# A change to a kernel

A Trainium2 kernel in Tile. Each change is traced through the code before it is run; then its result is given, and at the end why.

## The inputs

From the reference program:

~~~python
D_MODEL = 1024
BATCH = 1
SEQ = 512
DEPTH = 1
DEC_BATCH = 8
DEC_SEQ = 4
PAST_LEN = 4096
PAGE_SIZE = 128
CONV_CH = 512
CONV_WIDTH = 31
N_SLOTS = 8
HEAD_DIM = 64
ATT_WIDTH = N_SLOTS * HEAD_DIM
WINDOWS = (128, 512, 2048)
DILATIONS = (1, 4, 16)
N_GROUPS = 3
SPAN = 128
BLOCK = 128
D_FF = -(-8 * D_MODEL // (3 * 256)) * 256
DN_ALPHA = (2 * DEPTH) ** 0.25
DN_BETA = (8 * DEPTH) ** -0.25
LN_EPS = 1e-5
QKV_OFF = 2 * CONV_CH
GATE_OFF = QKV_OFF + 3 * N_GROUPS * ATT_WIDTH
IN_WIDTH = GATE_OFF + 2 * D_MODEL
kernel_name = 'dilated_conformer_hybrid_step'
_first_inputs = setup_inputs
_narrow_inputs = setup_inputs
~~~

The reference program's inputs, by name, type and shape:

~~~text
x_prompt: float32 [1, 512, 1024]
x_sample: float32 [8, 4, 1024]
c_prompt: float32 [1, 1024]
c_sample: float32 [8, 1024]
cache_kv_g0: float32 [1, 8, 128, 2, 8, 64]
cache_kv_g1: float32 [1, 8, 512, 2, 8, 64]
cache_kv_g2: float32 [1, 8, 2048, 2, 8, 64]
state_conv: float32 [1, 8, 30, 512]
w_ada: float32 [1, 1024, 6144]
b_ada: float32 [1, 6144]
w_in: float32 [1, 1024, 7680]
b_in: float32 [1, 7680]
w_dw: float32 [1, 31, 512]
b_dw: float32 [1, 512]
conv_ln_g: float32 [1, 512]
conv_ln_b: float32 [1, 512]
w_pc: float32 [1, 512, 1024]
b_pc: float32 [1, 1024]
w_pa: float32 [1, 512, 1024]
b_pa: float32 [1, 1024]
w_out: float32 [1, 1024, 1024]
b_out: float32 [1, 1024]
ln1_g: float32 [1, 1024]
ln1_b: float32 [1, 1024]
w_gate: float32 [1, 1024, 2816]
w_up: float32 [1, 1024, 2816]
w_down: float32 [1, 2816, 1024]
ln2_g: float32 [1, 1024]
ln2_b: float32 [1, 1024]
~~~

## The kernel

This version passes the check below. Parts that the changes do not touch are left out, as marked.

~~~python
from contextlib import ExitStack
import concourse.bass as bass
import concourse.tile as tile
from concourse import mybir
from concourse._compat import with_exitstack
F32 = mybir.dt.float32
F32R = mybir.dt.float32r
AF = mybir.ActivationFunctionType
ALU = mybir.AluOpType
PSUM = bass.MemoryType.PSUM
DRAM = bass.MemoryType.DRAM
AX = mybir.AxisListType
D = 1024
NT = 544
NP = 512
NS = 32
HC = 272
NB = 8
NH = 8
CW = 31
FF_CHUNKS = ((0, 8), (8, 15), (15, 22))
ALPHA = 2.0 ** 0.25
EPS = 1e-5
BIG = 1e32
WR_BUFS = 4
DM = 7
XP = 3
LN1_CUTS = (1, 4)
QKV_ORDER = (7, 8, 6, 1, 4, 2, 5, 0, 3)
SLOPES = [2.0 ** -(h + 1) for h in range(NH)]
GDIL = (1, 4, 16)
GWIN = (128, 512, 2048)
VEC = {}
# ... lines 34 to 40 left out
NVEC = _o
CST = {}
# ... lines 43 to 46 left out
NCST = _o
@with_exitstack
def hybrid_step_kernel(ctx: ExitStack, tc: tile.TileContext, I, O):
    nc = tc.nc
    pe, act, dve, pool, sp = nc.tensor, nc.scalar, nc.vector, nc.gpsimd, nc.sync
    const = ctx.enter_context(tc.tile_pool(name="const", bufs=1))
    wrp = ctx.enter_context(tc.tile_pool(name="wr", bufs=WR_BUFS))
    whp = ctx.enter_context(tc.tile_pool(name="wh", bufs=3))
    wlp = ctx.enter_context(tc.tile_pool(name="wl", bufs=3))
    big = ctx.enter_context(tc.tile_pool(name="big", bufs=1))
    tmp = ctx.enter_context(tc.tile_pool(name="tmp", bufs=2))
    tmp4 = ctx.enter_context(tc.tile_pool(name="tmp4", bufs=4))
    one = ctx.enter_context(tc.tile_pool(name="one", bufs=1))
    dram = ctx.enter_context(tc.tile_pool(name="dram", bufs=2, space=DRAM))
    pmm = ctx.enter_context(tc.tile_pool(name="pmm", bufs=4, space=PSUM))
    ps_s = ctx.enter_context(tc.tile_pool(name="ps_s", bufs=2, space=PSUM))
    ps_t = ctx.enter_context(tc.tile_pool(name="ps_t", bufs=1, space=PSUM))
    ps_o = ctx.enter_context(tc.tile_pool(name="ps_o", bufs=1, space=PSUM))
    ctx.enter_context(tc.manual_schedule(engines={mybir.EngineType.PE, mybir.EngineType.Activation, mybir.EngineType.DVE, mybir.EngineType.Pool}))
    vec = const.tile([128, NVEC], F32, name="vec")
    cst = const.tile([128, NCST], F32, name="cst")
    modT = const.tile([128, 6, 8, 9], F32, name="modT")
    ones = const.tile([128, 128], F32, name="ones")
    epst = const.tile([128, 2], F32, name="epst")
    qb = const.tile([128, 60], F32, name="qb")
    xbb = const.tile([128, 8], F32, name="xbb")
    smp = const.tile([128, 4, 6 * NS], F32, name="smp")
    smv = const.tile([128, 4, NB, 32], F32, name="smv")
    def V(name, j=0, n=1):
        o, _ = VEC[name]
        return vec[:, o + j:o + j + n]
    def C(name):
        o, w = CST[name]
        return cst[:, o:o + w]
    def big_tile(i, shape, dt, name):
        return big.tile(shape, dt, tag=f"L{i}", name=name)
    stream = []
    done = []
    pos = {"load": 0, "prep": 0, "use": 0, "free": 0}
    PLOOK = 3
    raws, preps = {}, {}
    flags = set()
    res = {}
    gu_at = {}
    def add_w(src, nk=8, kind=None):
        stream.append((src, nk, kind))
        done.append(False)
    def load_more(limit=10 ** 6):
        while pos["free"] < len(stream) and done[pos["free"]]:
            pos["free"] += 1
        while pos["load"] < min(pos["free"] + WR_BUFS, len(stream), limit):
            src, nk, _ = stream[pos["load"]]
            t = wrp.tile([128, 8, 128], F32, tag="wr", name="wr")
            sp.dma_start(out=t[:, :nk], in_=src)
            raws[pos["load"]] = t
            pos["load"] += 1
    def prep_to(n):
        while pos["prep"] < min(n, len(stream)):
            i = pos["prep"]
            _, nk, kind = stream[i]
            if (kind is not None and kind[0] not in flags) or i not in raws:
                return
            raw = raws.pop(i)[:, :nk]
            if kind is None:
                hv = whp.tile([128, 8, 128], F32R, tag="wh", name="wh")[:, :nk]
                lv = wlp.tile([128, 8, 128], F32R, tag="wl", name="wl")[:, :nk]
            else:
                hv, lv = (ap[:, kind[2], :nk] for ap in res[kind[1]])
            act.copy(out=hv, in_=raw)
            dve.tensor_tensor(out=lv, in0=raw, in1=hv.bitcast(F32), op=ALU.subtract)
            preps[i] = (hv, lv)
            done[i] = True
            load_more()
            pos["prep"] += 1
    def w_next(look=PLOOK):
        i = pos["use"]
        prep_to(i + look)
        pos["use"] = i + 1
        return preps.pop(i)
# ... lines 126 to 136 left out
    for j, (k0, k1) in enumerate(FF_CHUNKS):
        for i in range(2 * k0, 2 * k1):
            gu_at[i] = len(stream)
            add_w(I["w_gu"][i], 8, ("gu", f"gu{i - 3}", 0) if 3 <= i < 5 else ("winograd",) if 6 <= i < 42 else None)
        for m in range(8):
            add_w(I["w_down"][m, :, k0:k1, :], k1 - k0, None if j < 2 else (f"wd{m // 4}", f"wd{m // 4}", m % 4))
    bg = []
    def tick():
        for g in list(bg):
            if next(g, "end") == "end":
                bg.remove(g)
# ... lines 148 to 160 left out
    def copies(n):
        cp_acc[0] += n
        while cp_acc[0] >= 1.0 and cp_pieces:
            cp_acc[0] -= 1.0
            o, i = cp_pieces.pop(0)
            act.dma_start(out=o, in_=i)
    def mm_group(w, A, nk, halves=(0, 1)):
        hi, lo = w
        ps = {h: pmm.tile([128, 512], F32, tag="mm", name="mm") for h in halves}
        for k in range(nk):
            for h in halves:
                pe.matmul(ps[h][:, :HC], lhsT=hi[:, k], rhs=A[h][:, 0, k], start=(k == 0), stop=False)
                pe.matmul(ps[h][:, :HC], lhsT=hi[:, k], rhs=A[h][:, 1, k], start=False, stop=False)
            for h in halves:
                pe.matmul(ps[h][:, :HC], lhsT=lo[:, k], rhs=A[h][:, 0, k], start=False, stop=(k == nk - 1))
            if len(halves) == 2 and nk > 4 and k == nk // 2 - 1:
                tick()
        return ps
    ct = const.tile([128, 8, 9], F32, name="ct")
    csg = tmp.tile([128, HC], F32, tag="ln", name="csg")[:, :72].rearrange("p (k b) -> p k b", k=8)
    cpad = const.tile([128, 8, 32], F32, name="cpad")
# ... lines 182 to 204 left out
    def samp(ap):
        return ap.rearrange("p k (b t) -> p k b t", t=4)
    def bc(ap):
        return ap.unsqueeze(3).to_broadcast([128, ap.shape[1], 8, 4])
    def split_rows(src, A, k, a, n):
        act.copy(out=A[:, 0, k, a:a + n], in_=src)
        dve.tensor_tensor(out=A[:, 1, k, a:a + n], in0=src, in1=A[:, 0, k, a:a + n].bitcast(F32), op=ALU.subtract)
    def split_samp(src, A, ks=slice(0, 8)):
        act.copy(out=A[:, 0, ks, 240:], in_=src)
        dve.tensor_tensor(out=A[:, 1, ks, 240:], in0=src, in1=A[:, 0, ks, 240:].bitcast(F32), op=ALU.subtract)
    U = [big_tile(h, [128, 2, 8, HC], F32R, f"u{h}") for h in range(2)]
    def ada_mm(g):
        ps = ps_o.tile([128, 128], F32, tag="o", name="adaps")
        for k in range(8):
            for j in range(4):
                pe.matmul(ps[32 * j:32 * j + 32, :], lhsT=cpad[:, k], rhs=ga[g][:, k, 128 * j:128 * j + 128],
                          start=(k == 0), stop=(k == 7))
        return ps
    def make_u(g, ps):
        ms = tmp.tile([128, 128], F32, tag="PT", name="modsb")
        act.copy(out=ms, in_=ps)
        pt = ps_t.tile([128, 4, 32], F32, tag="t", name="modt")
# ... lines 227 to 232 left out
        for k in (2 * g, 2 * g + 1):
            u32 = tmp4.tile([128, NP], F32, tag="P", name="u32")
# ... lines 235 to 240 left out
        us = tmp.tile([128, 2, NS], F32, tag="w", name="us")
# ... lines 242 to 244 left out
    NE = 3
    early = [[(pmm if m < 2 else ps_s).tile([128, 512], F32, tag="mm" if m < 2 else "s", name="mm") for _ in range(2)] for m in range(NE)]
    ew = []
    def early_mm(g):
        for m in range(NE):
            hi, lo = ew[m]
            for k in (2 * g, 2 * g + 1):
                for h in range(2):
                    o = early[m][h][:, :HC]
                    pe.matmul(o, lhsT=hi[:, k], rhs=U[h][:, 0, k], start=(k == 0), stop=False)
                    pe.matmul(o, lhsT=hi[:, k], rhs=U[h][:, 1, k], start=False, stop=False)
                for h in range(2):
                    pe.matmul(early[m][h][:, :HC], lhsT=lo[:, k], rhs=U[h][:, 0, k], start=False, stop=(k == 7))
# ... lines 258 to 277 left out
    def ada_load(c):
        t = big_tile(aslots[c], [128, 2, 2048], F32, f"gb{c}")
        pool.dma_start(out=t, in_=I["w_ada12"][c])
        abox[c] = t
    def ada_gen():
        for r in (1, 2):
            ps = ps_o.tile([128, 512], F32, tag="o", name="adaps2")
# ... lines 285 to 301 left out
            ms = tmp4.tile([128, 512], F32, tag="P", name="modsb2")
            act.copy(out=ms, in_=ps)
            yield
            pt = ps_t.tile([128, 4, 128], F32, tag="t", name="modt2")
# ... lines 306 to 325 left out
    def glu_evict(m, ps):
        i, which = m // 2, m % 2
        bias = V("b_in", m)
        if which == 0:
            sgs[i] = tmp.tile([128, NT], F32, tag="w", name="sg")
# ... lines 331 to 351 left out
    def ln_core(z, nk, scratch, width, wait):
        acc = tmp.tile([128, HC], F32, tag="ln", name="lnacc")
        dve.tensor_reduce(out=acc, in_=z.rearrange("p k n -> p n k"), axis=AX.X, op=ALU.add)
        for _ in range(wait):
            yield
        ps = ps_o.tile([128, 512], F32, tag="o", name="lnps")
# ... lines 358 to 363 left out
        acc2 = tmp.tile([128, HC], F32, tag="ln", name="lnacc2")
        dve.tensor_reduce(out=acc2, in_=scratch.rearrange("p k n -> p n k"), axis=AX.X, op=ALU.add)
        for _ in range(wait):
            yield
        ps2 = ps_o.tile([128, 512], F32, tag="o", name="lnps2")
        pe.matmul(ps2[:, :HC], lhsT=ones, rhs=acc2, start=True, stop=True)
        sd = tmp.tile([128, HC], F32, tag="ln", name="lnsd")
# ... lines 371 to 374 left out
    def conv_gen():
# ... lines 376 to 395 left out
        Y = big_tile(2, [128, 2, 2, 4, HC], F32R, "yconv")
        for h in range(2):
            hs = slice(h * HC, (h + 1) * HC)
            sd = yield from ln_core(y[:, :, hs], 4, scr[:, :, hs], 512.0, wait=2)
            yield
            pool.tensor_tensor(out=y[:, :, hs], in0=y[:, :, hs], in1=sd.unsqueeze(1).to_broadcast([128, 4, HC]), op=ALU.mult)
# ... lines 402 to 414 left out
    def attn_gen(hp, qk, gap=3, hook=None, late=None):
        vT = one.tile([128, 1536], F32, tag="vT", name="vT").rearrange("p (g i c) -> p g i c", g=3, i=4)
        for g in range(3):
            pt = (ps_t if g == 0 else ps_s).tile([128, 512], F32, tag="t" if g == 0 else "s", name="vtp")
# ... lines 419 to 422 left out
        st = tmp.tile([128, 2, 4, 2, 2], F32, tag="st", name="st")
        P, PT, osb = {}, {}, []
        def scores(s):
# ... lines 426 to 428 left out
            Ss = [ps_s.tile([128, 512], F32, tag="s", name="S") for _ in range(2)]
# ... lines 430 to 435 left out
            for hh in range(2):
                S = Ss[hh]
                p = tmp4.tile([128, 512], F32, tag="P", name="P")
# ... lines 439 to 452 left out
        def flip(s, hh):
            p = P.pop((s, hh))
            pt = ps_t.tile([128, 512], F32, tag="t", name="pt")
            for j in (0, 1, 2, 3) if s else (0, 1, 3):
                pe.transpose(pt[:, j * 128:(j + 1) * 128], p[:, j * 128:(j + 1) * 128], ident)
            q = tmp.tile([128, 512], F32, tag="PT", name="PT")
            if s:
                act.copy(out=q, in_=pt)
            else:
                act.copy(out=q[:, :256], in_=pt[:, :256])
                act.copy(out=q[:, 384:], in_=pt[:, 384:])
            PT[s, hh] = q
        def values(s):
            if not osb:
                osb.append(one.tile([128, 2, NP], F32, tag="osb", name="osb"))
            pt = [PT.pop((s, hh)) for hh in range(2)]
            o = ps_o.tile([128, 2, 128], F32, tag="o", name="o")
# ... lines 470 to 496 left out
    def combine_gen(hp, st, osb):
        dx = dram.tile([NP, 4], F32, tag="dx", name="dx")
        stn = tmp.tile([128, 4, 2, 2], F32, tag="stn", name="stn")
        sp.dma_start(out=dx.rearrange("(j r) v -> j (r v)", r=4), in_=st[:, 0].rearrange("p r h v -> p (r h v)"))
        sp.dma_start(out=stn.rearrange("p k h v -> p k (h v)"), in_=dx.rearrange("(k p) v -> p k v", p=128))
        for _ in range(3 if hp == 2 else 4):
# ... lines 503 to 505 left out
        f = tmp.tile([128, 4, 4, 2], F32, tag="f", name="f")
# ... lines 507 to 518 left out
        for kd in range(2):
            fx.append(tmp.tile([128, 4, 2, 64], F32, tag="w", name="fx"))
# ... lines 521 to 525 left out
        for _ in range(2):
            yield
        if not att:
            ATT = big_tile(4, [128, 2, 2, 4, HC], F32R, "att")
            att.extend([ATT[:, 0], ATT[:, 1]])
        F = []
        for kd in range(2):
            fb = ps_s.tile([128, 512], F32, tag="s", name="fb")
# ... lines 534 to 546 left out
    def attn_chain():
        while chain or not idle[0]:
            if chain:
                yield from chain.pop(0)
            else:
                yield
# ... lines 553 to 590 left out
    for _ in ada12:
# ... lines 592 to 596 left out
    def load_k(b):
        KT = big_tile(5, [128, 9, 4, 132], F32, "KT")
        for g in range(3):
            sp.dma_start(out=KT[:, 3 * g:3 * g + 3], in_=I["kt"][b, :, 3 * g:3 * g + 3])
        live["k", b] = KT
    def load_v(b):
        VV = big_tile(6, [128, 9, 512], F32, "VV")
        for g in range(3):
            sp.dma_start(out=VV[:, 3 * g:3 * g + 3], in_=I["vv"][b, :, 3 * g:3 * g + 3])
        live["v", b] = VV
    def at(ap, off, dims):
        return bass.AP(ap.tensor, ap.offset + off, [list(ap.ap[0])] + [list(d) for d in dims])
    def decode_gen():
        qt = [tmp4.tile([128, 512], F32, tag="P", name="qbk") for _ in range(2)]
        pd = [tmp4.tile([128, 512], F32, tag="P", name="pd") for _ in range(2)]
        for q in qt:
            pool.memset(q[:, :312], 0.0)
        def scores(b):
# ... lines 615 to 625 left out
            S = ps_s.tile([128, 396], F32, tag="s", name="Sd")
# ... lines 627 to 632 left out
            sd = tmp.tile([128, 2], F32, tag="sd", name="sdd")
# ... lines 634 to 642 left out
        def flip(b):
            p, PTd, b0 = pd[b % 2], ptd[b % 2], 32 * (b % 4)
            pt = ps_t.tile([128, 512], F32, tag="t", name="ptd")
            for g in range(3):
                pe.transpose(pt[:, g * 128:(g + 1) * 128], p[:, g * 132:g * 132 + 128], ident)
            pe.transpose(pt[0:b0 + 12, 384:512], p[:, 396 - b0:408], ident)
            act.copy(out=PTd[:, 256:384], in_=pt[:, :128])
            for g in range(2):
                act.copy(out=at(PTd, 128 * g, ((8, 4), (4, 2), (33, 4))), in_=at(pt, 128 + 128 * g, ((32, 4), (4, 2), (1, 4))))
            act.copy(out=PTd[b0:b0 + 12, 384:], in_=pt[b0:b0 + 12, 384:])
        def values(b):
            VV, PTd, b0 = live.pop(("v", b)), ptd[b % 2], 32 * (b % 4)
            o = ps_o.tile([128, 128], F32, tag="o", name="od")
# ... lines 656 to 668 left out
        def collect(b):
            ob = qt[b % 2][:, 320:448]
            pa = ps_t.tile([128, 4, 4], F32, tag="t", name="pa")
            for hh in range(2):
                pe.matmul(pa[64 * hh:64 * hh + 64], lhsT=ob[:, 64 * hh:64 * hh + 64], rhs=C("sel")[:, 16 * hh:16 * hh + 16],
                          start=True, stop=True)
            dve.tensor_copy(out=as32[:, :, 4 * b:4 * b + 4], in_=pa)
        scores(0)
        yield
        dbuf = one.tile([128, 1536], F32, tag="vT", name="dbuf")
        Vn = dbuf[:, :1024].rearrange("p (a n) -> p a n", a=2)
        as32 = dbuf[:, 1024:1152].rearrange("p (c n) -> p c n", c=4)
        for a in range(2):
            vps = ps_t.tile([128, 512], F32, tag="t", name="vps")
# ... lines 683 to 686 left out
        ptd = [tmp.tile([128, 512], F32, tag="PT", name="PTd") for _ in range(2)]
# ... lines 688 to 703 left out
        act.copy(out=att[1][:, 0, :, 240:], in_=as32)
# ... lines 705 to 708 left out
    while conv in bg:
        tick()
    Y = box["Y"]
# ... lines 712 to 722 left out
    GA = big_tile(2, [128, 8, NT], F32, "ga")
# ... lines 724 to 732 left out
    M = [big_tile(5 + h, [128, 2, 8, HC], F32R, f"mrg{h}") for h in range(2)]
    late = []
    G9 = const.tile([128, 8, 9], F32, name="G9")
    B9 = const.tile([128, 8, 9], F32, name="B9")
    agb = const.tile([128, 2, 8], F32, name="agb")
# ... lines 738 to 744 left out
    def merge_split(m, mg, h):
        act.copy(out=M[h][:, 0, m], in_=mg[:, h * HC:(h + 1) * HC])
        dve.tensor_tensor(out=M[h][:, 1, m], in0=mg[:, h * HC:(h + 1) * HC], in1=M[h][:, 0, m].bitcast(F32), op=ALU.subtract)
    for m in range(8):
        ps = mm_group(w_next(), att, 4)
        mg = tmp.tile([128, NT], F32, tag="w", name="mg")
# ... lines 751 to 772 left out
    def bt(ap):
        return ap.rearrange("p (b t) -> p b t", t=4)
    u2 = {}
    class Stats:
        def __init__(self, h, eng):
            self.h, self.eng = h, eng
        def zt(self, k, n=1):
            hs = slice(self.h * HC, (self.h + 1) * HC)
            return z[:, k, hs] if n == 1 else z[:, k:k + n, hs]
        def square(self, k):
            sq = tmp4.tile([128, 512], F32, tag="P", name="lnsq")[:, :HC]
            act.activation(out=sq, in_=self.zt(k), func=AF.Square)
            return sq
        def shift(self, k):
            c = self.c[:, :HC].unsqueeze(1).to_broadcast([128, 2, HC])
            dve.scalar_tensor_tensor(out=self.zt(k, 2), in0=c, scalar=-1.0 / 256, in1=self.zt(k, 2), op0=ALU.mult, op1=ALU.add)
        def add(self, k):
            self.eng.tensor_tensor(out=self.s, in0=self.s, in1=self.zt(k), op=ALU.add)
            pool.tensor_tensor(out=self.q, in0=self.q, in1=self.square(k), op=ALU.add)
        def feed(self, m):
            if m == 1:
                self.s = tmp.tile([128, 512], F32, tag="PT", name="lns")[:, :HC]
                dve.tensor_tensor(out=self.s, in0=self.zt(0), in1=self.zt(1), op=ALU.add)
            elif m == 3:
                self.c = ps_o.tile([128, 512], F32, tag="o", name="lnc")
# ... lines 798 to 800 left out
            elif m == 4:
# ... lines 802 to 804 left out
                self.q = tmp.tile([128, 512], F32, tag="PT", name="lnq")[:, :HC]
# ... lines 806 to 813 left out
        def finish(self, tail, pairs=(0, 2)):
            if tail:
                pq = ps_t.tile([128, 512], F32, tag="t", name="lnps2")
                pd = ps_o.tile([128, 512], F32, tag="o", name="lnps")
# ... lines 818 to 823 left out
            else:
                self.add(7)
                yield
                pq = ps_t.tile([128, 512], F32, tag="t", name="lnps2")
                pd = ps_o.tile([128, 512], F32, tag="o", name="lnps")
                pe.matmul(pd[:, :HC], lhsT=ones, rhs=self.s, start=True, stop=True)
                pe.matmul(pq[:, :HC], lhsT=ones, rhs=self.q, start=True, stop=True)
            nd = tmp.tile([128, HC], F32, tag="ln", name="lnnd")
            sd = tmp.tile([128, HC], F32, tag="ln", name="lnsd")
# ... lines 833 to 843 left out
    TF = []
    def f32(ap):
        return ap.bitcast(F32)
    def ln1_gen(h, stats):
        sd = yield from stats.finish(False, (0, 2) if h else ())
        A = big_tile(5 + h, [128, 2, 8, HC], F32R, f"u2{h}")
        n1 = HC if h == 0 else 240
        a = {}
        def low(k):
            dve.tensor_tensor(out=A[:, 1, k], in0=a.pop(k), in1=A[:, 0, k].bitcast(F32), op=ALU.subtract)
        for k in range(8):
            zk = stats.zt(k)
            dve.tensor_tensor(out=zk, in0=zk, in1=sd, op=ALU.mult)
            ak = a[k] = tmp4.tile([128, 512], F32, tag="P", name="u2a")[:, :HC] if h == 0 else TF[0][:, 2 + k // 4, k % 4]
            act.activation(out=ak[:, :n1], in_=zk[:, :n1], func=AF.Identity, scale=G9[:, k, 0:1], bias=B9[:, k, 0:1])
            if h == 1:
                pool.tensor_tensor(out=bt(ak[:, 240:]), in0=bt(zk[:, 240:]), in1=G9[:, k, 1:9].unsqueeze(2).to_broadcast([128, 8, 4]), op=ALU.mult)
                pool.tensor_tensor(out=bt(ak[:, 240:]), in0=bt(ak[:, 240:]), in1=B9[:, k, 1:9].unsqueeze(2).to_broadcast([128, 8, 4]), op=ALU.add)
            act.copy(out=A[:, 0, k], in_=ak)
            if k - 1 in a:
                low(k - 1)
            if k == 7 or (h == 0 and k in LN1_CUTS):
                low(k)
                if k < 7:
                    yield
        u2[h] = A
        if h == 0:
            for k in range(8):
                if k % 2 == 0:
                    yield
                zk = stats.zt(k)
                act.activation(out=zk, in_=zk, func=AF.Identity, scale=agb[:, 0, k:k + 1], bias=agb[:, 1, k:k + 1])
    wo = []
    for h in range(2):
        stats = Stats(h, dve)
        for m in range(8):
# ... lines 880 to 891 left out
            if h == 1:
                a = tmp.tile([128, NS], F32, tag="w", name="zsa")
# ... lines 894 to 900 left out
            if h == 1 and m == 3:
                TF.append(big_tile(0, [128, 4, 4, HC], F32, "tf"))
                for i in range(2):
                    pool.tensor_tensor(out=TF[0][:, i], in0=f32(u2[0][:, 0, 4 * i:4 * i + 4]),
                                       in1=f32(u2[0][:, 1, 4 * i:4 * i + 4]), op=ALU.add)
        while bg:
            tick()
        bg.append(ln1_gen(h, stats))
        tick()
    def gu_evict(pg, pu, Hs, fi):
        hs = list(pg)
        sg = {}
        for h in hs:
            sg[h] = tmp.tile([128, HC], F32, tag="w", name="sgf")
            act.activation(out=sg[h], in_=pg[h][:, :HC], func=AF.Sigmoid)
        for h in hs:
            dve.tensor_tensor(out=sg[h], in0=sg[h], in1=pg[h][:, :HC], op=ALU.mult)
        for h in hs:
            dve.tensor_tensor(out=sg[h], in0=sg[h], in1=pu[h][:, :HC], op=ALU.mult)
        for h in hs:
            act.copy(out=Hs[h][:, 0, fi], in_=sg[h])
        for h in hs:
            dve.tensor_tensor(out=Hs[h][:, 1, fi], in0=sg[h], in1=Hs[h][:, 0, fi].bitcast(F32), op=ALU.subtract)
    def down_evict(ps, m, h):
        n1 = HC if h == 0 else 240
        zz = z[:, m, h * HC:(h + 1) * HC]
        dve.scalar_tensor_tensor(out=zz[:, :n1], in0=ps[:, :n1], scalar=modT[:, 5, m, 0:1], in1=zz[:, :n1], op0=ALU.mult, op1=ALU.add)
        if h == 1:
            a = tmp.tile([128, NS], F32, tag="w", name="da")
            dve.tensor_tensor(out=bt(a), in0=bt(ps[:, 240:HC]), in1=modT[:, 5, m, 1:9].unsqueeze(2).to_broadcast([128, 8, 4]), op=ALU.mult)
            dve.tensor_tensor(out=zz[:, 240:], in0=zz[:, 240:], in1=a, op=ALU.add)
# ... lines 932 to 944 left out
    UNITS = ("A11", "S1", "S2", "S3", "A12", "A22", "S4")
    LEAD = 5
    rw, place, los, sums, T, own = {}, {}, [], {}, {}, {}
    def rhs_of(n):
        return T[n] if n in T else {"A11": u2[0][:, :, 0:4], "A12": u2[0][:, :, 4:8], "S4": u2[1][:, :, 4:8]}[n]
    def raw_of(f):
        if f not in rw:
            i = gu_at[2 * f]
            rw[f] = (raws.pop(i), raws.pop(i + 1))
        return rw[f]
    def add_up(f, n):
        g, u = raw_of(f)
        o = sums[f, n] = own["SS"][:, len(sums) % 3]
        x, y, op = {
            "S1": lambda: (u[:, 0:4], u[:, 4:8], ALU.add),
            "S2": lambda: (sums[f, "S1"], g[:, 0:4], ALU.subtract),
            "S3": lambda: (g[:, 0:4], u[:, 0:4], ALU.subtract),
            "S4": lambda: (g[:, 4:8], sums[f, "S2"], ALU.subtract),
        }[n]()
        pool.tensor_tensor(out=o, in0=x, in1=y, op=op)
    def src_of(f, n):
        g, u = raw_of(f)
        return {"A11": g[:, 0:4], "A12": g[:, 4:8], "A22": u[:, 4:8]}[n] if n[0] == "A" else sums[f, n]
    def unit_low():
        if los:
            f, j = los.pop(0)
            hi, lo = place[f, j]
            dve.tensor_tensor(out=lo, in0=src_of(f, UNITS[j]), in1=f32(hi), op=ALU.subtract)
            if UNITS[j] == "A22":
                assert (f, "S4") in sums
                i = gu_at[2 * f]
                done[i] = done[i + 1] = True
                load_more()
                assert pos["prep"] == i
                pos["prep"] = i + 2
    def unit_high(f, j):
        if UNITS[j] == "S4":
            at = (own["S4"][:, 0], own["S4"][:, 1])
        else:
            if j // 2 not in ring:
                ring[j // 2] = (whp.tile([128, 8, 128], F32R, tag="wh", name="wh"), wlp.tile([128, 8, 128], F32R, tag="wl", name="wl"))
            at = tuple(t[:, 4 * (j % 2):4 * (j % 2) + 4] for t in ring[j // 2])
        place[f, j] = at
        act.copy(out=at[0], in_=src_of(f, UNITS[j]))
        los.append((f, j))
    def unit(f, j):
        unit_high(f, j)
        unit_low()
    def product(f, j, ps, first):
        hi, lo = place.pop((f, j))
        B = rhs_of(UNITS[j])
        for k in range(4):
            pe.matmul(ps[:, :HC], lhsT=hi[:, k], rhs=B[:, 0, k], start=(first and k == 0), stop=False, skip_group_check=not first)
            pe.matmul(ps[:, :HC], lhsT=hi[:, k], rhs=B[:, 1, k], start=False, stop=False, skip_group_check=not first)
            pe.matmul(ps[:, :HC], lhsT=lo[:, k], rhs=B[:, 0, k], start=False, stop=(k == 3), skip_group_check=not first)
    def small(pool_, tag):
        return pool_.tile([128, NT if tag == "w" else 512], F32, tag=tag, name="wg")[:, :HC]
    rest = []
    idle_work = []
    def flush():
        while rest:
            rest.pop(0)()
    def seven(f, fi, Hs, coming, hooks):
        X, Zd, Y, Zc = [pmm.tile([128, 512], F32, tag="mm", name="mm") for _ in range(4)]
        s1, U2, C22, C21, C12 = small(tmp, "PT"), small(tmp4, "P"), small(tmp4, "P"), small(tmp, "PT"), small(tmp4, "P")
        sg0, sg1 = small(tmp, "w"), small(tmp, "w")
        def tt(o, a, b, op):
            dve.tensor_tensor(out=o, in0=a, in1=b, op=op)
        def p1():
            act.copy(out=s1, in_=X[:, :HC])
        def p6():
            tt(U2, s1, Y[:, :HC], ALU.add)
        def p7():
            tt(C22, U2, Zc[:, :HC], ALU.add)
            tt(C22, C22, Zd[:, :HC], ALU.add)
        def p2():
            act.activation(out=sg0, in_=X[:, :HC], func=AF.Sigmoid)
            tt(sg0, sg0, X[:, :HC], ALU.mult)
        def p4():
            tt(C21, U2, Zc[:, :HC], ALU.add)
            tt(sg0, sg0, C21, ALU.mult)
            act.copy(out=Hs[0][:, 0, fi], in_=sg0)
        def p3():
            tt(Hs[0][:, 1, fi], sg0, f32(Hs[0][:, 0, fi]), ALU.subtract)
            tt(C12, U2, Zd[:, :HC], ALU.add)
            act.activation(out=sg1, in_=C12, func=AF.Sigmoid)
        def e1():
            tt(sg1, sg1, C12, ALU.mult)
            tt(sg1, sg1, C22, ALU.mult)
            act.copy(out=Hs[1][:, 0, fi], in_=sg1)
        def e2():
            tt(Hs[1][:, 1, fi], sg1, f32(Hs[1][:, 0, fi]), ALU.subtract)
        tgt = (X, Zd, Y, Zc, X, Zc, Zd)
        after = ((), (p1,), (), (p6,), (p7,), (p2,), (p4,))
        for j in range(7):
            product(f, j, tgt[j], j < 4)
            unit_low()
            if j == 0:
                add_up(f, "S4")
                if f + 1 in coming:
                    add_up(f + 1, "S1")
            elif j in (1, 3) and f + 1 in coming:
                add_up(f + 1, ("S2", "S3")[j // 2])
            n = j + LEAD
            if n < 7:
                unit_high(f, n)
            elif f + 1 in coming:
                unit_high(f + 1, n - 7)
            if rest:
                rest.pop(0)()
            for g in after[j]:
                g()
            if j in hooks:
                hooks[j]()
            if idle_work and j > 2:
                idle_work.pop(0)()
        rest.extend((p3, e1, e2))
        pos["use"] += 2
    ring = {}
    for j, (k0, k1) in enumerate(FF_CHUNKS):
        nf = k1 - k0
        H = [big_tile(2 + h, [128, 2, 8, HC], F32R, f"h{j}{h}") for h in range(2)]
        wg = [f for f in range(k0, k1) if 3 <= f < 21]
        if j == 0:
# ... lines 1069 to 1082 left out
            second = [p.tile([128, 512], F32, tag=t, name="mm") for p, t in ((ps_s, "s"), (ps_s, "s"), (ps_t, "t"), (ps_o, "o"))]
            tf, f = TF[0], 3
            TB = big_tile(1, [128, 2, 2, 4, HC], F32R, "tb")
            T["S1"], T["S2"] = TB[:, 0], TB[:, 1]
            t3 = one.tile([128, 4, HC], F32, tag="vT", name="t3")
            t4 = one.tile([128, 4, HC], F32, tag="osb", name="t4")
            prep_to(pos["use"] + 1)
            pool.tensor_tensor(out=t3, in0=tf[:, 3], in1=tf[:, 2], op=ALU.subtract)
            for i in range(2):
                gu_evict({0: first[2 * i]}, {0: first[2 * i + 1]}, H, i)
            dve.tensor_tensor(out=tf[:, 0], in0=tf[:, 2], in1=tf[:, 0], op=ALU.subtract)
            act.copy(out=T["S1"][:, 0], in_=tf[:, 0])
            dve.tensor_tensor(out=tf[:, 3], in0=tf[:, 3], in1=tf[:, 0], op=ALU.subtract)
            pool.tensor_tensor(out=t4, in0=tf[:, 1], in1=tf[:, 3], op=ALU.subtract)
            act.copy(out=T["S2"][:, 0], in_=tf[:, 3])
            dve.tensor_tensor(out=T["S1"][:, 1], in0=tf[:, 0], in1=f32(T["S1"][:, 0]), op=ALU.subtract)
            dve.tensor_tensor(out=T["S2"][:, 1], in0=tf[:, 3], in1=f32(T["S2"][:, 0]), op=ALU.subtract)
            A = u2[1]
            for k in range(8):
                for i in range(4):
# ... lines 1103 to 1106 left out
                    pe.matmul(ps, lhsT=hi[:, k], rhs=A[:, 1, k], start=False, stop=(k == 7))
            pg = mm_group(w_next(2), u2, 8)
            TA = big_tile(0, [128, 2, 2, 4, HC], F32R, "ta")
            T["S3"], T["A22"] = TA[:, 0], TA[:, 1]
            act.copy(out=T["S3"][:, 0], in_=t3)
            gu_evict({1: second[0]}, {1: second[1]}, H, 0)
            dve.tensor_tensor(out=T["S3"][:, 1], in0=t3, in1=f32(T["S3"][:, 0]), op=ALU.subtract)
            act.copy(out=T["A22"][:, 0], in_=t4)
            own["SS"] = one.tile([128, 3, 4, 128], F32, tag="vT", name="ss")
            for n in ("S1", "S2", "S3"):
                add_up(f, n)
            gu_evict({1: second[2]}, {1: second[3]}, H, 1)
            dve.tensor_tensor(out=T["A22"][:, 1], in0=t4, in1=f32(T["A22"][:, 0]), op=ALU.subtract)
            own["S4"] = one.tile([128, 2, 4, 128], F32R, tag="osb", name="s4")
            pu = mm_group(w_next(1), u2, 8)
            for n in range(4):
                unit(f, n)
            gu_evict(pg, pu, H, 2)
            unit(f, 4)
            for k in range(8):
                zk = z[:, k, HC:NT]
                idle_work.append(lambda k=k, zk=zk: pool.tensor_scalar(
                    out=zk, in0=zk, scalar1=agb[:, 0, k:k + 1], scalar2=agb[:, 1, k:k + 1], op0=ALU.mult, op1=ALU.add))
        for f in wg:
            hooks = {}
            if f == wg[-1]:
                u = pos["use"] + 2
                hooks = {2: lambda: prep_to(u + 1), 4: lambda: prep_to(u + 2)}
            seven(f, f - k0, H, wg, hooks)
            copies(0.8)
        ring.clear()
        if j == 2:
            flush()
            pg = mm_group(w_next(), u2, 8)
            pu = mm_group(w_next(), u2, 8)
            gu_evict(pg, pu, H, nf - 1)
            copies(0.8)
            res["wd0"] = [big_tile(i, [128, 4, 8, 128], F32R, f"wd0{i}") for i in (0, 1)]
            flags.add("wd0")
        else:
            flush()
            for m in range(8):
                ps = mm_group(w_next(), H, nf)
                for h in range(2):
                    down_evict(ps[h], m, h)
                copies(0.4)
                if m == 5:
                    add_up(k1, "S1")
                    add_up(k1, "S2")
                    add_up(k1, "S3")
                    unit(k1, 0)
                    unit(k1, 1)
                if m == 6:
                    unit(k1, 2)
                    unit(k1, 3)
                if m == 7:
                    unit(k1, 4)
    res["wd1"] = [big_tile(i, [128, 4, 8, 128], F32R, f"wd1{i}") for i in (5, 6)]
    flags.add("wd1")
    wd = []
# ... lines 1167 to 1182 left out
def _tiles(w):
    import numpy as np
    kk, mm = w.shape
    return np.ascontiguousarray(w.reshape(kk // 128, 128, mm // 128, 128).transpose(2, 1, 0, 3))
def _cols(v):
    return v.reshape(-1, 128).T
# ... lines 1189 to 1213 left out
def _in_order():
    cols = []
    for i in range(4):
        cols += [512 + 128 * i, 128 * i]
    for hp in range(4):
        for idx in QKV_ORDER:
            cols.append(1024 + (idx // 3) * 1536 + (idx % 3) * 512 + hp * 128)
    cols += [5632 + 128 * m for m in range(16)]
    return [c // 128 for c in cols]
def kernel(**inputs):
# ... lines 1224 to 1232 left out
    gu = np.stack([_tiles(a["w_gate"][0]), _tiles(a["w_up"][0])], axis=1).reshape(44, 128, 8, 128)
# ... lines 1234 to 1276 left out
    arrays, I, O = {}, {}, {}
    for n, v in ins.items():
        v = np.ascontiguousarray(v)
        arrays[f"in_{n}"] = v
        I[n] = nc.dram_tensor(f"in_{n}", v.shape, mybir.dt.from_np(v.dtype), kind="ExternalInput").ap()
    for n, s in outs.items():
        O[n] = nc.dram_tensor(f"out_{n}", s, F32, kind="ExternalOutput").ap()
# ... lines 1284 to 1300 left out
        kvsam.append(np.concatenate([old, new[g]], axis=1)[None])
# ... lines 1302 to 1307 left out
~~~

## The check

Each version is built for the chip and then run in the instruction-level simulator with its race detector on. The run must end, and the outputs must be finite and agree with the reference within bounds. A version can fail by a data race, a semaphore race, a deadlock, NaN or inf, wrong values, a read of memory that it has not written, or a refusal by the build. The simulator fills memory that was never written with NaN and refuses most reads of bytes that still belong to an earlier tile. Tile gives a tile its slot at its first write; tiles of one tag take their slots in the order in which the code first writes them, while other ready work may be reordered; a deadlock over slots is found when the kernel is built.

## Change 1, to the kernel above

~~~diff
--- before.py
+++ after.py
@@ -137,7 +137,7 @@
     for j, (k0, k1) in enumerate(FF_CHUNKS):
         for i in range(2 * k0, 2 * k1):
             gu_at[i] = len(stream)
-            add_w(I["w_gu"][i], 8, ("gu", f"gu{i - 3}", 0) if 3 <= i < 5 else ("winograd",) if 6 <= i < 42 else None)
+            add_w(I["w_gu"][i], 8, ("gu", f"gu{i - 3}", 0) if 3 <= i < 5 else ("blocks",) if 8 <= i < 42 else None)
         for m in range(8):
             add_w(I["w_down"][m, :, k0:k1, :], k1 - k0, None if j < 2 else (f"wd{m // 4}", f"wd{m // 4}", m % 4))
     bg = []
@@ -868,10 +868,12 @@
                     yield
         u2[h] = A
         if h == 0:
+            yield
             for k in range(8):
                 if k % 2 == 0:
                     yield
                 zk = stats.zt(k)
+                act.activation(out=TF[0][:, k // 4, k % 4], in_=zk, func=AF.Identity, scale=G9[:, k, 0:1], bias=B9[:, k, 0:1])
                 act.activation(out=zk, in_=zk, func=AF.Identity, scale=agb[:, 0, k:k + 1], bias=agb[:, 1, k:k + 1])
     wo = []
     for h in range(2):
@@ -900,9 +902,6 @@
                 prep_to(pos["prep"] + 1)
             if h == 1 and m == 3:
                 TF.append(big_tile(0, [128, 4, 4, HC], F32, "tf"))
-                for i in range(2):
-                    pool.tensor_tensor(out=TF[0][:, i], in0=f32(u2[0][:, 0, 4 * i:4 * i + 4]),
-                                       in1=f32(u2[0][:, 1, 4 * i:4 * i + 4]), op=ALU.add)
         while bg:
             tick()
         bg.append(ln1_gen(h, stats))
@@ -943,8 +942,7 @@
                 if h == 0:
                     yield
     UNITS = ("A11", "S1", "S2", "S3", "A12", "A22", "S4")
-    LEAD = 5
-    rw, place, los, sums, T, own = {}, {}, [], {}, {}, {}
+    rw, place, sums, T, own = {}, {}, set(), {}, {}
     def rhs_of(n):
         return T[n] if n in T else {"A11": u2[0][:, :, 0:4], "A12": u2[0][:, :, 4:8], "S4": u2[1][:, :, 4:8]}[n]
     def raw_of(f):
@@ -954,42 +952,47 @@
         return rw[f]
     def add_up(f, n):
         g, u = raw_of(f)
-        o = sums[f, n] = own["SS"][:, len(sums) % 3]
-        x, y, op = {
-            "S1": lambda: (u[:, 0:4], u[:, 4:8], ALU.add),
-            "S2": lambda: (sums[f, "S1"], g[:, 0:4], ALU.subtract),
-            "S3": lambda: (g[:, 0:4], u[:, 0:4], ALU.subtract),
-            "S4": lambda: (g[:, 4:8], sums[f, "S2"], ALU.subtract),
-        }[n]()
+        SS = own["SS"]
+        o, x, y, op = {
+            "S1": (SS[:, 2], u[:, 0:4], u[:, 4:8], ALU.add),
+            "S2": (SS[:, 0], SS[:, 2], g[:, 0:4], ALU.subtract),
+            "S3": (SS[:, 1], g[:, 0:4], u[:, 0:4], ALU.subtract),
+            "S4": (SS[:, 2], g[:, 4:8], SS[:, 0], ALU.subtract),
+        }[n]
         pool.tensor_tensor(out=o, in0=x, in1=y, op=op)
+        sums.add((f, n))
     def src_of(f, n):
         g, u = raw_of(f)
-        return {"A11": g[:, 0:4], "A12": g[:, 4:8], "A22": u[:, 4:8]}[n] if n[0] == "A" else sums[f, n]
-    def unit_low():
-        if los:
-            f, j = los.pop(0)
-            hi, lo = place[f, j]
-            dve.tensor_tensor(out=lo, in0=src_of(f, UNITS[j]), in1=f32(hi), op=ALU.subtract)
-            if UNITS[j] == "A22":
-                assert (f, "S4") in sums
+        assert n[0] == "A" or (f, n) in sums
+        return {"A11": g[:, 0:4], "A12": g[:, 4:8], "A22": u[:, 4:8], "S1": own["SS"][:, 2], "S4": own["SS"][:, 2], "S2": own["SS"][:, 0:2]}[n]
+    def unit_high(f, n, twice=False):
+        j = UNITS.index(n)
+        if n == "S4":
+            hi, lo = own["S4"][:, 0], own["S4"][:, 1]
+        else:
+            if j // 2 not in ring:
+                ring[j // 2] = (whp.tile([128, 8, 128], F32R, tag="wh", name="wh"), wlp.tile([128, 8, 128], F32R, tag="wl", name="wl"))
+            hi, lo = (t[:, 4 * (j % 2):4 * (j % 2) + (8 if n == "S2" else 4)] for t in ring[j // 2])
+        act.copy(out=hi, in_=src_of(f, n))
+        if n == "S2":
+            place[f, 2], place[f, 3] = (hi[:, 0:4], lo[:, 0:4]), (hi[:, 4:8], lo[:, 4:8])
+        else:
+            place[f, j] = (hi, lo)
+        seen = f32(hi)
+        if twice:
+            seen = ps_t.tile([128, 4, 128], F32, tag="t", name="hip")
+            act.copy(out=seen, in_=f32(hi))
+        def low():
+            dve.tensor_tensor(out=lo, in0=src_of(f, n), in1=seen, op=ALU.subtract)
+            if n == "A22":
                 i = gu_at[2 * f]
                 done[i] = done[i + 1] = True
                 load_more()
-                assert pos["prep"] == i
+                assert pos["prep"] == i and (f, "S4") in sums
                 pos["prep"] = i + 2
-    def unit_high(f, j):
-        if UNITS[j] == "S4":
-            at = (own["S4"][:, 0], own["S4"][:, 1])
-        else:
-            if j // 2 not in ring:
-                ring[j // 2] = (whp.tile([128, 8, 128], F32R, tag="wh", name="wh"), wlp.tile([128, 8, 128], F32R, tag="wl", name="wl"))
-            at = tuple(t[:, 4 * (j % 2):4 * (j % 2) + 4] for t in ring[j // 2])
-        place[f, j] = at
-        act.copy(out=at[0], in_=src_of(f, UNITS[j]))
-        los.append((f, j))
-    def unit(f, j):
-        unit_high(f, j)
-        unit_low()
+        return low
+    def unit(f, n):
+        unit_high(f, n)()
     def product(f, j, ps, first):
         hi, lo = place.pop((f, j))
         B = rhs_of(UNITS[j])
@@ -999,72 +1002,96 @@
             pe.matmul(ps[:, :HC], lhsT=lo[:, k], rhs=B[:, 0, k], start=False, stop=(k == 3), skip_group_check=not first)
     def small(pool_, tag):
         return pool_.tile([128, NT if tag == "w" else 512], F32, tag=tag, name="wg")[:, :HC]
-    rest = []
-    idle_work = []
+    rest = {}
+    def later(name):
+        if name in rest:
+            rest.pop(name)()
     def flush():
-        while rest:
-            rest.pop(0)()
-    def seven(f, fi, Hs, coming, hooks):
-        X, Zd, Y, Zc = [pmm.tile([128, 512], F32, tag="mm", name="mm") for _ in range(4)]
-        s1, U2, C22, C21, C12 = small(tmp, "PT"), small(tmp4, "P"), small(tmp4, "P"), small(tmp, "PT"), small(tmp4, "P")
-        sg0, sg1 = small(tmp, "w"), small(tmp, "w")
+        for n in list(rest):
+            later(n)
+    def seven(f, fi, Hs, nxt, hooks):
+        def bank():
+            return pmm.tile([128, 512], F32, tag="mm", name="mm")[:, :HC]
         def tt(o, a, b, op):
             dve.tensor_tensor(out=o, in0=a, in1=b, op=op)
-        def p1():
-            act.copy(out=s1, in_=X[:, :HC])
-        def p6():
-            tt(U2, s1, Y[:, :HC], ALU.add)
-        def p7():
-            tt(C22, U2, Zc[:, :HC], ALU.add)
-            tt(C22, C22, Zd[:, :HC], ALU.add)
-        def p2():
-            act.activation(out=sg0, in_=X[:, :HC], func=AF.Sigmoid)
-            tt(sg0, sg0, X[:, :HC], ALU.mult)
-        def p4():
-            tt(C21, U2, Zc[:, :HC], ALU.add)
-            tt(sg0, sg0, C21, ALU.mult)
-            act.copy(out=Hs[0][:, 0, fi], in_=sg0)
-        def p3():
-            tt(Hs[0][:, 1, fi], sg0, f32(Hs[0][:, 0, fi]), ALU.subtract)
-            tt(C12, U2, Zd[:, :HC], ALU.add)
+        sg0, sg1 = small(tmp, "w"), small(tmp, "w")
+        X = bank()
+        product(f, 0, X, True)
+        later("c12")
+        later("lo0")
+        later("m1")
+        lo = unit_high(f, "S4")
+        lo()
+        later("a22")
+        if nxt:
+            add_up(f + 1, "S1")
+        Zd = bank()
+        product(f, 1, Zd, True)
+        s1 = small(tmp, "PT")
+        act.copy(out=s1, in_=X)
+        later("hi1")
+        if nxt:
+            lo = unit_high(f + 1, "A11", True)
+            later("lo1")
+            lo()
+            add_up(f + 1, "S2")
+            add_up(f + 1, "S3")
+        else:
+            later("lo1")
+        Y = bank()
+        product(f, 2, Y, True)
+        U2 = small(tmp4, "P")
+        if nxt:
+            lo = unit_high(f + 1, "S1", True)
+        tt(U2, s1, Y, ALU.add)
+        if nxt:
+            lo()
+            add_up(f + 1, "S4")
+        if 2 in hooks:
+            hooks[2]()
+        Zc = bank()
+        product(f, 3, Zc, True)
+        C22 = ps_s.tile([128, 512], F32, tag="s", name="c22")[:, :HC]
+        U3 = small(tmp4, "P")
+        tt(U3, U2, Zc, ALU.add)
+        tt(C22, U3, Zd, ALU.add)
+        if nxt:
+            unit(f + 1, "S2")
+        product(f, 4, X, False)
+        act.activation(out=sg0, in_=X, func=AF.Sigmoid)
+        tt(sg0, sg0, X, ALU.mult)
+        if nxt:
+            unit(f + 1, "A12")
+        if 4 in hooks:
+            hooks[4]()
+        product(f, 5, Zc, False)
+        C21 = ps_o.tile([128, 512], F32, tag="o", name="c21")[:, :HC]
+        tt(C21, U2, Zc, ALU.add)
+        tt(C21, sg0, C21, ALU.mult)
+        if nxt:
+            rest["a22"] = unit_high(f + 1, "A22")
+        act.copy(out=Hs[0][:, 0, fi], in_=C21)
+        product(f, 6, Zd, False)
+        C12 = ps_s.tile([128, 512], F32, tag="s", name="c12")[:, :HC]
+        def c12():
+            tt(C12, U2, Zd, ALU.add)
             act.activation(out=sg1, in_=C12, func=AF.Sigmoid)
-        def e1():
+        def lo0():
+            tt(Hs[0][:, 1, fi], C21, f32(Hs[0][:, 0, fi]), ALU.subtract)
+        def m1():
             tt(sg1, sg1, C12, ALU.mult)
-            tt(sg1, sg1, C22, ALU.mult)
-            act.copy(out=Hs[1][:, 0, fi], in_=sg1)
-        def e2():
-            tt(Hs[1][:, 1, fi], sg1, f32(Hs[1][:, 0, fi]), ALU.subtract)
-        tgt = (X, Zd, Y, Zc, X, Zc, Zd)
-        after = ((), (p1,), (), (p6,), (p7,), (p2,), (p4,))
-        for j in range(7):
-            product(f, j, tgt[j], j < 4)
-            unit_low()
-            if j == 0:
-                add_up(f, "S4")
-                if f + 1 in coming:
-                    add_up(f + 1, "S1")
-            elif j in (1, 3) and f + 1 in coming:
-                add_up(f + 1, ("S2", "S3")[j // 2])
-            n = j + LEAD
-            if n < 7:
-                unit_high(f, n)
-            elif f + 1 in coming:
-                unit_high(f + 1, n - 7)
-            if rest:
-                rest.pop(0)()
-            for g in after[j]:
-                g()
-            if j in hooks:
-                hooks[j]()
-            if idle_work and j > 2:
-                idle_work.pop(0)()
-        rest.extend((p3, e1, e2))
+            tt(C22, sg1, C22, ALU.mult)
+        def hi1():
+            act.copy(out=Hs[1][:, 0, fi], in_=C22)
+        def lo1():
+            tt(Hs[1][:, 1, fi], C22, f32(Hs[1][:, 0, fi]), ALU.subtract)
+        rest.update(c12=c12, lo0=lo0, m1=m1, hi1=hi1, lo1=lo1)
         pos["use"] += 2
     ring = {}
     for j, (k0, k1) in enumerate(FF_CHUNKS):
         nf = k1 - k0
         H = [big_tile(2 + h, [128, 2, 8, HC], F32R, f"h{j}{h}") for h in range(2)]
-        wg = [f for f in range(k0, k1) if 3 <= f < 21]
+        wg = [f for f in range(k0, k1) if 4 <= f < 21]
         if j == 0:
             flat = [[H[h][:, p, 4:8].rearrange("p a n -> p (a n)")[:, :1024].rearrange("p (a n) -> p a n", n=128)
                      for p in range(2)] for h in range(2)]
@@ -1087,16 +1114,17 @@
             t3 = one.tile([128, 4, HC], F32, tag="vT", name="t3")
             t4 = one.tile([128, 4, HC], F32, tag="osb", name="t4")
             prep_to(pos["use"] + 1)
-            pool.tensor_tensor(out=t3, in0=tf[:, 3], in1=tf[:, 2], op=ALU.subtract)
+            def keep(k):
+                zk = z[:, k, HC:NT]
+                act.activation(out=zk, in_=zk, func=AF.Identity, scale=agb[:, 0, k:k + 1], bias=agb[:, 1, k:k + 1])
             for i in range(2):
                 gu_evict({0: first[2 * i]}, {0: first[2 * i + 1]}, H, i)
             dve.tensor_tensor(out=tf[:, 0], in0=tf[:, 2], in1=tf[:, 0], op=ALU.subtract)
             act.copy(out=T["S1"][:, 0], in_=tf[:, 0])
+            dve.tensor_tensor(out=t3, in0=tf[:, 3], in1=tf[:, 2], op=ALU.subtract)
             dve.tensor_tensor(out=tf[:, 3], in0=tf[:, 3], in1=tf[:, 0], op=ALU.subtract)
-            pool.tensor_tensor(out=t4, in0=tf[:, 1], in1=tf[:, 3], op=ALU.subtract)
             act.copy(out=T["S2"][:, 0], in_=tf[:, 3])
-            dve.tensor_tensor(out=T["S1"][:, 1], in0=tf[:, 0], in1=f32(T["S1"][:, 0]), op=ALU.subtract)
-            dve.tensor_tensor(out=T["S2"][:, 1], in0=tf[:, 3], in1=f32(T["S2"][:, 0]), op=ALU.subtract)
+            dve.tensor_tensor(out=t4, in0=tf[:, 1], in1=tf[:, 3], op=ALU.subtract)
             A = u2[1]
             for k in range(8):
                 for i in range(4):
@@ -1106,61 +1134,75 @@
                     pe.matmul(ps, lhsT=lo[:, k], rhs=A[:, 0, k], start=False, stop=False)
                     pe.matmul(ps, lhsT=hi[:, k], rhs=A[:, 1, k], start=False, stop=(k == 7))
             pg = mm_group(w_next(2), u2, 8)
+            for i in range(2):
+                gu_evict({1: second[2 * i]}, {1: second[2 * i + 1]}, H, i)
+            dve.tensor_tensor(out=T["S1"][:, 1], in0=tf[:, 0], in1=f32(T["S1"][:, 0]), op=ALU.subtract)
+            prep_to(pos["use"] + 2)
+            pu = mm_group(w_next(2), u2, 8)
+            dve.tensor_tensor(out=T["S2"][:, 1], in0=tf[:, 3], in1=f32(T["S2"][:, 0]), op=ALU.subtract)
             TA = big_tile(0, [128, 2, 2, 4, HC], F32R, "ta")
             T["S3"], T["A22"] = TA[:, 0], TA[:, 1]
             act.copy(out=T["S3"][:, 0], in_=t3)
-            gu_evict({1: second[0]}, {1: second[1]}, H, 0)
+            keep(0)
+            keep(1)
             dve.tensor_tensor(out=T["S3"][:, 1], in0=t3, in1=f32(T["S3"][:, 0]), op=ALU.subtract)
             act.copy(out=T["A22"][:, 0], in_=t4)
+            keep(2)
+            keep(3)
             own["SS"] = one.tile([128, 3, 4, 128], F32, tag="vT", name="ss")
+            gu_evict(pg, pu, H, 2)
+            prep_to(pos["use"] + 2)
+            f = 4
             for n in ("S1", "S2", "S3"):
                 add_up(f, n)
-            gu_evict({1: second[2]}, {1: second[3]}, H, 1)
+            pg = mm_group(w_next(2), u2, 8)
             dve.tensor_tensor(out=T["A22"][:, 1], in0=t4, in1=f32(T["A22"][:, 0]), op=ALU.subtract)
             own["S4"] = one.tile([128, 2, 4, 128], F32R, tag="osb", name="s4")
+            for k in range(4, 8):
+                keep(k)
+            unit(f, "A11")
+            unit(f, "S1")
+            add_up(f, "S4")
             pu = mm_group(w_next(1), u2, 8)
-            for n in range(4):
-                unit(f, n)
-            gu_evict(pg, pu, H, 2)
-            unit(f, 4)
-            for k in range(8):
-                zk = z[:, k, HC:NT]
-                idle_work.append(lambda k=k, zk=zk: pool.tensor_scalar(
-                    out=zk, in0=zk, scalar1=agb[:, 0, k:k + 1], scalar2=agb[:, 1, k:k + 1], op0=ALU.mult, op1=ALU.add))
+            unit(f, "S2")
+            gu_evict(pg, pu, H, 3)
+            unit(f, "A12")
+            rest["a22"] = unit_high(f, "A22")
         for f in wg:
             hooks = {}
             if f == wg[-1]:
                 u = pos["use"] + 2
                 hooks = {2: lambda: prep_to(u + 1), 4: lambda: prep_to(u + 2)}
-            seven(f, f - k0, H, wg, hooks)
+            seven(f, f - k0, H, f + 1 in wg, hooks)
             copies(0.8)
         ring.clear()
         if j == 2:
+            res["wd0"] = [big_tile(i, [128, 4, 8, 128], F32R, f"wd0{i}") for i in (0, 1)]
+            flags.add("wd0")
+            pg = mm_group(w_next(), u2, 8)
             flush()
-            pg = mm_group(w_next(), u2, 8)
             pu = mm_group(w_next(), u2, 8)
             gu_evict(pg, pu, H, nf - 1)
             copies(0.8)
-            res["wd0"] = [big_tile(i, [128, 4, 8, 128], F32R, f"wd0{i}") for i in (0, 1)]
-            flags.add("wd0")
         else:
-            flush()
             for m in range(8):
                 ps = mm_group(w_next(), H, nf)
+                if m == 0:
+                    flush()
                 for h in range(2):
                     down_evict(ps[h], m, h)
                 copies(0.4)
                 if m == 5:
-                    add_up(k1, "S1")
-                    add_up(k1, "S2")
-                    add_up(k1, "S3")
-                    unit(k1, 0)
-                    unit(k1, 1)
+                    for n in ("S1", "S2", "S3"):
+                        add_up(k1, n)
+                    unit(k1, "A11")
+                    unit(k1, "S1")
                 if m == 6:
-                    unit(k1, 2)
-                    unit(k1, 3)
+                    add_up(k1, "S4")
+                    unit(k1, "S2")
                 if m == 7:
-                    unit(k1, 4)
+                    unit(k1, "A12")
+                    rest["a22"] = unit_high(k1, "A22")
     res["wd1"] = [big_tile(i, [128, 4, 8, 128], F32R, f"wd1{i}") for i in (5, 6)]
     flags.add("wd1")
     wd = []
~~~

### Trace

1. Hunks in order.
   - `add_w`: kind "blocks" for items 8 to 41 replaces "winograd" for 6 to 41; items 6 and 7 (f=3) become ordinary `wh`/`wl` weights.
   - `ln1_gen`, h=0: one extra yield, and ScalarE writes `TF[0][:, k // 4, k % 4]`; the GpSimd sums into `TF[0]` go (tag L0).
   - `add_up`/`src_of`/`unit_high`: fixed slots of `own["SS"]` (S1 and S4 in 2, S2 in 0, S3 in 1), a joint S2+S3 unit, and an optional `hip` copy in `ps_t`.
   - `seven`: rewritten, with C22 and C12 in `ps_s`, C21 in `ps_o`, and a named `rest` dict for the tail.
   - Chunk 0 head: f=3 by `mm_group`, `keep(k)` on ScalarE, and reordered T operands.
   - Chunk ends: for j=2, `wd0` allocated earlier and `flush()` after `pg`; for j<2, `flush()` moves to after the m=0 `mm_group`.

2. Weight stream. Let b be `gu_at[0]`, with four items used before `prep_to(pos["use"] + 1)`. That call preps item 4. `w_next(2)` preps to b+6; `prep_to(pos["use"] + 2)`, with use=b+5, preps item 6. After the second `w_next(2)` use is b+6, and the next `prep_to` reaches b+8. The f=3 pair is taken, giving use=prep=b+8=`gu_at[8]`. The assertion `pos["prep"] == i` for f=4 holds. "blocks" is never put in `flags`, so items 8 and up stay raw. Their raws fit the window of free+4.

3. `wh` slots (3). Items 5, 6 and 7 hold them. `unit(f, "A11")` opens ring[0] after the f=3 gate group has been written, so item 5 is dead. "S2" opens ring[1] after item 7's group, and "A12" opens ring[2]. Each has a slot whose readers come earlier in the code. At a chunk's last f, hook 2 comes after product 1 (ring[0] dead) and hook 4 after product 3 (ring[1] dead). This closes.

4. `TF[0]` by ScalarE. Is the list filled before `TF[0]` is used? The passing code read `u2[0]` at h=1, m=3, so the generator had by then reached its next yield after setting it. The extra yield gives one more tick. The ticks of that loop are in lines 894-900, left out, so the exact trip is not shown. The value matches: `G9*zk+B9` comes before zk is overwritten with the `agb` form, and it equals hi+lo of `u2[0]`. Nothing printed contradicts it.

5. SS slots. S2 reads slot 2 (S1) and writes slot 0. S4 overwrites slot 2 only after S1's `lo()`. `add_up(f + 1, "S1")` overwrites S4(f) only after `unit_high(f, "S4")` and its `lo()`. At m=5 and m=6 the order is S1 unit, then `add_up(k1, "S4")`. The data order holds. The joint unit copies `[128, 2, 4, 128]` into `[128, 8, 128]`: 1024 elements per partition each, but of different rank. The printed lines do not show whether the builder accepts that, so no verdict rests on it.

6. Operands of `seven`. `tt(C22, U3, Zd)`, `tt(C21, sg0, C21)`, `tt(C22, sg1, C22)` and the `hip` subtraction each have one PSUM tensor input. The Trainium skill's PSUM page says that a VectorE instruction may take at most one. The outputs in PSUM are fp32. GpSimd touches only SS and raws. This is legal.

7. Partial sums. X holds product 0, is copied to s1, then product 4 is added. Zc is read into U3 after product 3, then takes product 5. Zd is read into C22 before product 6. C12 is U2+Zd after product 6. These are the sums of the old `tgt` table. Each bank is its own tile with one `start` on product 0 to 3, so no other group clears its bits.

8. Tail order between two f in one chunk. `rest` holds c12, lo0, m1, hi1, lo1 and a22. In `seven(f+1)`, c12, lo0 and m1 come after product 0, hi1 after product 1, lo1 before Y. Zd(f) is last read in c12, before Zd(f+1) is written. C22(f) is last read in lo1, before C22(f+1). sg1(f) is last read in m1, before sg0(f+1). The products read only u2/T and weights, never H, so a late H is harmless here.

9. Tail order at the end of chunk 0. The last f is 7, fi=7, with nxt False. `seven` leaves c12, lo0, m1, hi1 and lo1 in `rest`. These write `Hs[0][:, 1, 7]` (lo0), `Hs[1][:, 0, 7]` (hi1) and `Hs[1][:, 1, 7]` (lo1). The next lines are `ps = mm_group(w_next(), H, nf)` and then `if m == 0: flush()`. Here the reader is `mm_group` with nk=8. Does something between run the tail? `w_next` only calls `prep_to`; `tick()` at k=3 advances the generators in `bg`; `rest` is emptied only by `later` and `flush`. No printed line puts either into `bg`.

10. So at k=7 `mm_group` writes matmuls with `rhs=A[h][:, 0, k]` and `rhs=A[h][:, 1, k]`, that is `H[1][:, 0, 7]`, `H[1][:, 1, 7]` and `H[0][:, 1, 7]`, before their writers exist in program order. Dependencies follow trace order, so the later writes become write-after-read; nothing makes the matmul wait for them. PE is also under `manual_schedule`.

11. What do those bytes hold? `flat` views `H[h][:, p, 4:8]` as 1088 elements and takes `[:, :1024]`, the home of the early gate weights. Index fi=7 spans elements 816 to 1087. Elements 816 to 1023 hold stale weights where the `gu` preps wrote, and 1024 to 1087 (columns 208 to 271 of fi=7) are written in this tile by no printed line before the read. L2 and L3 were in use by earlier tiles (`Y` and `GA` on L2, for instance). The matmul therefore reads bytes of tile `h0{h}` never written for it. Chunk 1 repeats it at k=6 with nf=7, in H tiles that have no weights in them at all.

12. Could something else stop it sooner? The same `mm_group` takes two `mm` banks while Zd(7) still awaits c12. X, Y and Zc have no later access, so three slots can be released and two are needed; with slots from a free pool that is no cycle. If slots rotated strictly, the second bank would be Zd's and wait on a c12 that needs a later flush. For j=2, `pg` reads `u2`, so flush after it is harmless to data, with the same bank question. `wd0` on L0 and L1 follows the last products on TA and TB, so that closes.

13. `keep(k)` scales z columns 272 to 543 on ScalarE after `u2[1]` and `TF[0]` have been made and before the first `down_evict`. It replaces the GpSimd work with the same `agb` operands, so it closes.

14. Weighing. The fault of steps 9 to 11 holds on every schedule: the first down projection of chunk 0 reads the last H column block before the tail that writes it. The simulator refuses or flags such a read. Less certain are a slot cycle in `mm` at the same place and the rank mismatch of the S2 copy. The forecast is a read of unwritten bytes or another tile's bytes.

Verdict before the run: it reads memory that it has not written, or goes out of bounds (chance of passing: 4 in 100).

### Result

The version read memory that it had not written, or went out of bounds.

~~~text
RuntimeError: Attempt to read data for sbuf tensor h00_7327 (id: 499) accessed memory that's potentially conflicting with
  - ga_5381 (line 82, id: 372)
~~~

## Trying a fix

Steps 9 to 11 found this fault. In the message, `h00_7327` (id 499) is chunk 0's `H[0]`, and `ga_5381` (id 372) is the earlier tile on L2. A repair must run the whole tail before the first `mm_group` on `H`. The j=2 branch needs none, since its groups read `u2`.

~~~diff
--- before.py
+++ after.py
@@ -1186,8 +1186,7 @@
             copies(0.8)
         else:
+            flush()
             for m in range(8):
                 ps = mm_group(w_next(), H, nf)
-                if m == 0:
-                    flush()
                 for h in range(2):
                     down_evict(ps[h], m, h)
~~~

With `flush()` before the loop, lo0, hi1 and lo1 write column block 7 in chunk 0 and block 6 in chunk 1 before the first down matmul reads them, so Tile orders those reads. The placement matches the passing kernel, adds no tile and frees Zd earlier. The build already succeeded, which settles the S2 rank doubt and the slot doubt of that version. What stays open is a race or wrong value later in the run, hidden until now. Chance of passing: 88 in 100.

The patched version passed the check.

The pass confirms that the tail has to stand ahead of the read in the code. It does not prove the change's other hunks one by one, and the patched version was not run on a chip. The patch cures the fault and gives up only the m=0 group ahead of the tail in chunks 0 and 1. "before the first `mm_group`" is more than is needed: the tail need only precede that group's last k.

## Why change 1 failed

The rule, borne out by the run and the repair: Tile draws dependencies in the order of the code, so a write that comes later in the code does not feed an earlier read. Before the change `flush()` stood ahead of the m loop and kept `H` complete. By the code a chip would be harmed: m=0 would multiply stale bytes in chunks 0 and 1.

The trace in hindsight. Step 9 decided it, by finding that nothing printed empties `rest` between `seven` and the first `mm_group`; step 11 supplied the ownership arithmetic. One phrase of step 11 is wrong: items 3 and 4, which carry the `gu` kinds, are an up block and a gate block (`gu` stacks gate and up in turn), not gate weights alone. Nothing rests on it.

The failing read came in the simulator, so the build had finished. That settles the slot cycle doubted in step 12 and the rank mismatch of the S2 copy in step 5. Neither stopped the version, and the patched version keeps both the S2 copy and the j=2 order.

Step 4 rested partly on left-out ticks. The patched version keeps that code and passes.

To carry over. When a change defers a loop's last writes into a list of pending calls, find where the list is emptied after the final trip and check that this stands before the first reader of those bytes in program order.
